# A change to a kernel

A Trainium2 kernel in raw Bass. Each change is traced through the code before it is run; then its result is given, and at the end why.

## The inputs

From the reference program:

~~~python
D_MODEL = 1024
BATCH = 1
SEQ = 256
DEPTH = 1
DEC_BATCH = 1
DEC_SEQ = 32
PAST_LEN = 512
CHUNK = 64
Q_BLOCK = 128
D_INNER = 2 * D_MODEL
SSM_HEAD_DIM = 64
SSM_HEADS = D_INNER // SSM_HEAD_DIM
SSM_GROUPS = 8
HEADS_PER_GROUP = SSM_HEADS // SSM_GROUPS
SSM_STATE = 128
CONV_WIDTH = 4
CONV_DIM = D_INNER + 2 * SSM_GROUPS * SSM_STATE
MLA_HEADS = 16
QK_NOPE = 128
QK_ROPE = 64
V_HEAD = 128
Q_RANK = 512
KV_RANK = 512
ROPE_THETA = 10000.0
ATTN_SCALE = (QK_NOPE + QK_ROPE) ** -0.5
D_FF = 4 * D_MODEL
RMS_EPS = 1e-6
LN_EPS = 1e-5
ALPHA = (2 * DEPTH) ** 0.25
BETA = (8 * DEPTH) ** -0.25
IN_SPLITS = [2 * D_MODEL,
             2 * D_MODEL + D_INNER,
             2 * D_MODEL + D_INNER + CONV_DIM,
             2 * D_MODEL + D_INNER + CONV_DIM + SSM_HEADS,
             2 * D_MODEL + D_INNER + CONV_DIM + SSM_HEADS + Q_RANK]
IN_COLS = 2 * D_MODEL + D_INNER + CONV_DIM + SSM_HEADS + Q_RANK + KV_RANK + QK_ROPE
~~~

The reference program's inputs, by name, type and shape:

~~~text
x_prompt: float32 [1, 256, 1024]
x_sample: float32 [1, 32, 1024]
cache_ckv: float32 [1, 1, 512, 512]
cache_kpe: float32 [1, 1, 512, 64]
state_ssm: float32 [1, 1, 32, 64, 128]
state_conv: float32 [1, 1, 3, 4096]
w_in: float32 [1, 1024, 9312]
b_gate: float32 [1, 2048]
conv_w: float32 [1, 4, 4096]
conv_b: float32 [1, 4096]
dt_bias: float32 [1, 32]
a_log: float32 [1, 32]
d_skip: float32 [1, 32]
ssm_norm_g: float32 [1, 2048]
w_ssm_proj: float32 [1, 2048, 1024]
q_norm_g: float32 [1, 512]
w_q_b: float32 [1, 512, 3072]
kv_norm_g: float32 [1, 512]
w_uk: float32 [1, 512, 16, 128]
w_uv: float32 [1, 512, 16, 128]
w_mla_proj: float32 [1, 2048, 1024]
w_out: float32 [1, 1024, 1024]
ln1_g: float32 [1, 1024]
ln1_b: float32 [1, 1024]
w_up: float32 [1, 1024, 4096]
w_down: float32 [1, 4096, 1024]
ln2_g: float32 [1, 1024]
ln2_b: float32 [1, 1024]
~~~

## The kernel

This version passes the check below. Parts that the changes do not touch are left out, as marked.

~~~python
from contextlib import ExitStack
import concourse.bass as bass
from concourse import mybir
F32 = mybir.dt.float32
F32R = mybir.dt.float32r
ALU = mybir.AluOpType
ACT = mybir.ActivationFunctionType
AX = mybir.AxisListType.X
P = 128
D_MODEL = 1024
SEQ, DEC_SEQ, PAST = 256, 32, 512
T = SEQ + DEC_SEQ
D_INNER = 2048
HEADS_SSM, GROUPS, STATE = 32, 8, 128
HPG = HEADS_SSM // GROUPS
CONV_DIM = D_INNER + 2 * GROUPS * STATE
# ... lines 17 to 19 left out
D_FF = 4096
SCALE = (NOPE + ROPE) ** -0.5
ALPHA = 2 ** 0.25
RMS_EPS, LN_EPS = 1e-6, 1e-5
CHUNK = 64
KB = D_MODEL // P
RB = RANK // P
XB = D_INNER // P
CB = CONV_DIM // P
FB = D_FF // P
# ... lines 30 to 38 left out
N_QKV = N_SSD + 4 * GROUPS
N_SSM = N_QKV + 2 * RB
N_ATT = N_SSM + 2 * KB
ATT_CHUNKS = 8
ROUNDS = HEADS // 4
N_MLA = N_ATT + ATT_CHUNKS * ROUNDS
N_OUT = N_MLA + 2 * KB
# ... lines 46 to 51 stand in the diff
V_SSMG = V_GATE + 2 * KB
V_QG = V_SSMG + XB
V_KVG = V_QG + RB
V_LN1G = V_KVG + RB
V_LN1B = V_LN1G + KB
V_LN2G = V_LN1B + KB
V_LN2B = V_LN2G + KB
# ... lines 59 to 61 left out
V_EPS = V_ALOG + 1
V_LNEPS = V_EPS + 1
V_ALL = V_LNEPS + 1
C_ID, C_ONE, C_TRI, C_MASK, C_COS, C_SIN, C_ALL = 0, 128, 416, 544, 928, 1216, 1504
# ... lines 66 to 69 left out
def chunk_order():
# ... lines 71 to 76 left out
    for g in range(GROUPS):
# ... lines 78 to 80 left out
    names += [("o", b) for b in range(KB)] + [("u", b) for b in range(FB)]
# ... lines 82 to 92 left out
def acc_turns(names):
    turns = {}
    for name in names:
        keys = [name]
        if name[0] == "qb":
            keys = [(*name, 0), (*name, 1)]
        elif name[0] in "msd" and name[2]:
            keys = []
        elif name[0] == "s" and name[1] < 4:
            keys = []
        for key in keys:
# ... lines 104 to 111 left out
def layer_program(nc, wst, xT, misc, vecs, consts, ukT, cacheT, cacheK, kpeT, stateS, stateC,
                  o_y, o_ckv, o_kpe, o_ssm, o_conv):
    ctx = ExitStack()
    with ctx:
        base = (nc.sbuf_base + 31) // 32 * 32
        end = [0]
        def at(name, shape, off, dt=F32):
            n = 4
            for s in shape[1:]:
                n *= s
            assert base + off + n <= nc.sbuf_usable_end, (name, off, n)
            end[0] = off + n
            return nc.alloc_sbuf_tensor_at(name, shape, dt, offset=base + off)
        def after(name, shape, dt=F32):
            return at(name, shape, (end[0] + 31) // 32 * 32, dt)
# ... lines 127 to 145 left out
        Z_XH = here()
# ... lines 147 to 154 left out
        Z_A = here()
# ... lines 156 to 181 left out
        qn4 = at("qn4", [P, 4, T], Z_B)
# ... lines 183 to 188 left out
        rope_t = at("rope_t", [P, 4, T], end[0] - 4 * 384 * 4)
        vh = at("vh", [P, 2, 4, VDIM], end[0] - 4 * T * 4 + 4 * 384 * 4)
        qlat = after("qlat", [P, RB, P])
        olat_l = at("olat_l", [P, RB, P], end[0] - RB * P * 4, F32R)
        ssc = after("ssc", [P, KEYS])
        olat_h = at("olat_h", [P, RB, P], end[0] - KEYS * 4, F32R)
        ssT = at("ssT", [P, 5, P], end[0] - RB * P * 4 + KEYS * 4)
# ... lines 196 to 198 left out
        o_h = at("o_h", [P, HEADS, T], Z_A, F32R)
# ... lines 200 to 214 left out
        ysb = after("ysb", [P, 2, T])
        sqs = after("sqs", [P, 2, T])
        yt = after("yt", [P, 2, T])
        rstd = after("rstd", [P, 2, T])
        tm = after("tm", [P, T])
# ... lines 220 to 239 stand in the diff
        ps_row = psum("ps_row", [P, 2, 512])
        ps_cb = psum("ps_cb", [P, 512])
        ps_tr = psum("ps_tr", [P, 512])
        ps_s = psum("ps_s", [P, 512])
        ps_ss = psum("ps_ss", [P, 512])
        ps_att = [ps_row[:, 0, :], ps_row[:, 1, :], ps_cb[:, :], ps_tr[:, :]]
        ident = con[:, C_ID:C_ID + P]
        ones = con[:, C_ONE:C_ONE + P]
# ... lines 248 to 252 left out
        def v1(c, n=1):
            return vec[:, c:c + n]
        def sem(name):
            return ctx.enter_context(nc.semaphore(name))
        def sems(*names):
            return [sem(n) for n in names]
        x_in0, x_in1, misc_in, vec_in, con_in, cst_in = sems(
            "x_in0", "x_in1", "misc_in", "vec_in", "con_in", "cst_in")
        split_hi, split_lo, chunk_used, xh_done, xl_done = sems(
            "split_hi", "split_lo", "chunk_used", "xh_done", "xl_done")
        xp_state, xp_saved, xp_zero, tap3_done, tap_chain, conv_done, silu_done = sems(
            "xp_state", "xp_saved", "xp_zero", "tap3_done", "tap_chain", "conv_done", "silu_done")
        misc_done, dt_pre, m_dve, m_act, acum_ready, acum_split, dend_ready, m_pe, tok_ready = sems(
            "misc_done", "dt_pre", "m_dve", "m_act", "acum_ready", "acum_split", "dend_ready", "m_pe", "tok_ready")
        krot_done, kab_done, kpe_out, setup_done = sems("krot_done", "kab_done", "kpe_out", "setup_done")
        lat_sq, lat_sum, lat_std, lat_rec, lat_n, lat_hi, lat_lo = sems(
            "lat_sq", "lat_sum", "lat_std", "lat_rec", "lat_n", "lat_hi", "lat_lo")
        ckv_out, conv_out, ck_pe, ck_cp, ckt_cp, cache_in, kall_in = sems(
            "ckv_out", "conv_out", "ck_pe", "ck_cp", "ckt_cp", "cache_in", "kall_in")
        half_done, rope_m, rope_done, qz_ready, qlat_done, qlat_cp = sems(
            "half_done", "rope_m", "rope_done", "qz_ready", "qlat_done", "qlat_cp")
        sc_done, sc_evac, stat_step, amax, samax, aexp, saexp, p_norm, s_norm = sems(
            "sc_done", "sc_evac", "stat_step", "amax", "samax", "aexp", "saexp", "p_norm", "s_norm")
        at_done, at_cp, ssc_done, st_done, st_cp, ol_done, ol_hi, ol_lo = sems(
            "at_done", "at_cp", "ssc_done", "st_done", "st_cp", "ol_done", "ol_hi", "ol_lo")
        v_ready, o_done, o_evac, os_evac, o_hi, o_lo = sems(
            "v_ready", "o_done", "o_evac", "os_evac", "o_hi", "o_lo")
        rows_made, rows_done, seg_sub, seg_done, erow_done, exp_done, cb_done, m_done, c_done = sems(
            "rows_made", "rows_done", "seg_sub", "seg_done", "erow_done", "exp_done", "cb_done", "m_done", "c_done")
        tr_done, tr_free, xdt_done, wx_done, sdec_done, y_done, y_free, yz_done = sems(
            "tr_done", "tr_free", "xdt_done", "wx_done", "sdec_done", "y_done", "y_free", "yz_done")
        s_done, s_ready, sq_done, ss_done, var_in, std_done, rstd_done, bc_done = sems(
            "s_done", "s_ready", "sq_done", "ss_done", "var_in", "std_done", "rstd_done", "bc_done")
# ... lines 286 to 294 stand in the diff
        state_in = [sem(f"state_in{i}") for i in range(2)]
        s_stored = [sem(f"s_stored{i}") for i in range(2)]
        side_in = [sem(f"side_in{i}") for i in range(2)]
        def wait_used(engine, name):
            engine.wait_ge(chunk_used, SEQ_OF[name] + 1)
        def wait_evac(engine, key):
            engine.wait_ge(acc_free[TURN_OF[key] % 2], TURN_OF[key] // 2 + 1)
        def acc_of(key):
            return ps_acc[:, TURN_OF[key] % 2, :]
        def acc_sem(key):
            return acc_free[TURN_OF[key] % 2]
# ... lines 306 to 308 left out
        def _(sp):
            def load(s):
                if s >= RING:
                    sp.wait_ge(chunk_used, s - RING + 1)
# ... lines 313 to 326 left out
            for q in range(4):
                sp.wait_ge(y_ready, 2 * q + 2)
                sp.dma_start(o_y[:, 2 * q:2 * q + 2, :], d2[:, 2 * q:2 * q + 2, :]).then_inc(y_out, 16)
# ... lines 330 to 333 left out
            for p in range(2):
                sp.wait_ge(s_stored[p], 16 * GROUPS // 2)
        @block.tensor
        def _(pe):
            def passes(out, w, wl, mh, ml, first, last):
                pe.matmul(out, w, mh, start=first, stop=False)
                pe.matmul(out, w, ml, start=False, stop=False)
                return pe.matmul(out, wl, mh, start=False, stop=last)
            def open_turn(key):
                if TURN_OF[key] >= 2:
                    pe.wait_ge(acc_sem(key), TURN_OF[key] // 2)
                return acc_of(key)
            def part(name, k, n=P):
                slot = SEQ_OF[name] % RING
                c = slice(k * n, (k + 1) * n)
                return whi[:, slot, c], wlo[:, slot, c]
# ... lines 350 to 353 left out
            def dense(name, out, rows=x_rows, k0=0, first=True, last=True):
                wait_split(name)
                for k in range(8):
                    mm = passes(out[:, 0:T], *part(name, k), *rows(k0 + k), first and k == 0, last and k == 7)
                return mm.then_inc(chunk_used, 1)
# ... lines 359 to 362 left out
            def lat_sums(j):
                pe.wait_ge(lat_sq, RB * j + RB)
                for k in range(RB):
                    mm = pe.matmul(ps_att[j][:, 0:T], ones, qksq[:, RB * j + k, :], start=k == 0, stop=k == RB - 1)
# ... lines 367 to 370 left out
            for k in range(KB):
                mm = pe.matmul(ps_ss[0:96, 0:T], wmisc[:, k, :], x0[:, k, :], start=k == 0, stop=k == KB - 1)
# ... lines 373 to 393 left out
            for k in range(RB):
                mm = pe.transpose(ps_s[0:DEC_SEQ, k * P:(k + 1) * P], ckvn[:, k, SEQ:T], ident)
            mm.then_inc(ck_pe, 1)
            def q_part(i, c):
                wait_split(("qb", i, c))
                for j in range(2):
                    out = open_turn(("qb", i, c, j))
                    for k in range(RB):
                        mm = passes(out[:, 0:T], *part(("qb", i, c), RB * j + k), q_h[:, k, :], q_l[:, k, :],
                                    k == 0, k == RB - 1)
                    mm.then_inc(chunk_used if j else half_done, 1)
            def k_part(i, c):
                wait_split(("k", i, c))
                out = open_turn(("k", i, c))
                for j in range(2):
                    for k in range(RB):
                        mm = passes(out[:, j * SEQ:(j + 1) * SEQ], *part(("k", i, c), RB * j + k),
                                    ckv_h[:, k, 0:SEQ], ckv_l[:, k, 0:SEQ], k == 0, k == RB - 1)
                mm.then_inc(chunk_used, 1)
            def v_part(i, c):
                wait_split(("v", i, c))
                out = open_turn(("v", i, c))
                for t in range(2):
                    f = slice(t * P, (t + 1) * P)
                    for k in range(RB):
                        hi, lo = part(("v", i, c), k, 2 * P)
                        acc = out[:, t * 2 * P:(t + 1) * 2 * P]
                        pe.matmul(acc, ckv_h[:, k, f], hi, start=k == 0, stop=False)
                        pe.matmul(acc, ckv_h[:, k, f], lo, start=False, stop=False)
                        mm = pe.matmul(acc, ckv_l[:, k, f], hi, start=False, stop=k == RB - 1)
                mm.then_inc(v_ready, 1)
            def q_latent(i, h4):
                wait_evac(pe, ("qb", i, h4 // 2, h4 % 2))
                pe.wait_ge(side_in[h4 % 2], 16 * (2 * i + h4 // 2 + 1))
                for c in range(RB):
                    mm = pe.matmul(ps_s[:, c * P + 32 * h4:c * P + 32 * h4 + 32], side[:, h4 % 2, c * P:(c + 1) * P],
# ... lines 430 to 432 left out
            def scores(i):
# ... lines 434 to 445 left out
                for h4 in range(4):
                    f = slice(32 * h4, 32 * h4 + 32)
                    for q0, k1, c in blocks:
                        for half in range(2):
                            mm = pe.matmul(ps_att[h4][:, c:c + k1], qrot[f, half, q0:q0 + P], kab[f, half, 0:k1],
# ... lines 451 to 556 left out
            def tokens(g, t):
# ... lines 558 to 563 left out
                for j, b in enumerate((2 * g, 2 * g + 1, XB + g)):
                    mm = pe.transpose(ps_tr[0:n, j * P:(j + 1) * P], xc[:, b, c0:c0 + n], ident)
# ... lines 566 to 574 left out
            def outputs(g):
# ... lines 576 to 580 left out
                for pair in range(2):
# ... lines 582 to 596 left out
                    for e in range(2):
                        h4, hc = feed(e)
                        mm = pe.matmul(target(e)[:, SEQ:T], xdt[0:DEC_SEQ, 2, hc], segs[:, h4, :],
# ... lines 600 to 613 left out
            def square_sums(g):
# ... lines 615 to 618 left out
                pe.matmul(ps_ss[:, 0:T], ones, sqs[:, 1, :], start=False, stop=True).then_inc(ss_done, 1)
# ... lines 620 to 625 left out
            for g in range(GROUPS):
                dense(("z", 2 * g), open_turn(("z", 2 * g)))
                pe.wait_ge(silu_done, XB + GROUPS + g + 1)
# ... lines 629 to 634 left out
                dense(("gm", g), open_turn(("gm", g)))
                outputs(g)
                states(g)
                if g >= 4:
                    pe.wait_ge(var_in, g)
                    spread(g - 4, ps_ss)
                pe.wait_ge(o_lo, ROUNDS)
                out = open_turn(("m", g, 0))
                dense(("m", g, 0), out, o_rows, 0, True, False)
                if g + 1 < GROUPS:
                    decay_rows(g + 1)
                dense(("m", g, 1), out, o_rows, 8, False, True)
# ... lines 647 to 653 left out
            pe.wait_ge(y_free, GROUPS)
            pe.wait_ge(m_done, GROUPS)
            pe.wait_ge(tr_free, 3 * GROUPS)
            for b in range(4):
                dense(("s", b, 0), ps_att[b], yn_rows, 0, True, False)
                if b == 1:
                    pe.wait_ge(var_in, GROUPS)
                    pe.wait_ge(s_ready, GROUPS)
                    spread(4, ps_ss)
                    spread(5, ps_s)
                elif b == 2:
                    pe.wait_ge(norm_t, 5)
                    spread(6, ps_ss)
                    pe.wait_ge(norm_t, 6)
                    spread(7, ps_s)
            for b in range(4):
                dense(("s", b, 1), ps_att[b], yn_rows, 8, False, True)
            for b in range(4, KB):
# ... lines 672 to 686 stand in the diff
                pe.wait_ge(mix_lo, k + 1)
# ... lines 688 to 707 stand in the diff
                return ff_h[:, k, :], ff_l[:, k, :]
            for b in range(KB):
# ... lines 710 to 718 stand in the diff
                if s < CHUNKS:
                    act.wait_ge(raw_loaded[s % RING], 16 * (s // RING + 1))
                    if s >= RING:
                        act.wait_ge(chunk_used, s - RING + 1)
                    act.copy(whi[:, s % RING, :], wraw[:, s % RING, :]).then_inc(split_hi, 1)
            def ahead(name):
                hi(SEQ_OF[name] + LEAD)
            def x_high(j):
                c = slice(4 * j, 4 * j + 4)
                act.copy(xh[:, c, :], x0[:, c, :]).then_inc(xh_done, 1)
# ... lines 729 to 735 left out
            def latent(name, j):
                wait_used(act, name)
                act.activation(qksq[:, j, :], acc_of(name)[:, 0:T], ACT.Square).then_inc(lat_sq, 1)
                act.copy(qk[:, j, :], acc_of(name)[:, 0:T]).then_inc(acc_sem(name), 1)
            def lat_root(j):
                act.wait_ge(vec_in, 16)
                act.wait_ge(lat_sum, j + 1)
                act.activation(rqk[:, j, :], ps_att[j][:, 0:T], ACT.Sqrt, scale=1.0 / RANK,
                               bias=v1(V_EPS)).then_inc(lat_std, 1)
            def lat_high(j):
                act.wait_ge(lat_n, j + 1)
                act.copy((ckv_h if j else q_h)[:], (ckvn if j else qn)[:]).then_inc(lat_hi, 1)
# ... lines 748 to 761 left out
            act.activation(dt_a[:], dt_a[:], ACT.Ln, bias=1.0).then_inc(m_act, 1)
# ... lines 763 to 765 left out
            def conv_in(b):
# ... lines 767 to 774 left out
                act.copy(xp[:, u, 4:260], acc_of(name)[:, 0:SEQ]).then_inc(acc_sem(name), 1)
                wait_evac(act, name)
                act.wait_ge(xp_state, b + 1)
                act.activation(cv[:, u, :], xp[:, u, 4:XW], ACT.Identity, bias=v1(V_CONVB + b),
                               scale=v1(V_CONVW + 3 * CB + b)).then_inc(tap3_done, 1)
# ... lines 780 to 789 left out
            act.activation(wend[:, 0:SEQ], acum[:, 0:SEQ], ACT.Exp, bias=acum[:, SEQ - 1:SEQ],
                           scale=-1.0).then_inc(m_act, 1)
            act.activation(wend[:, SEQ:T], acum[:, SEQ:T], ACT.Exp, bias=acum[:, T - 1:T],
                           scale=-1.0).then_inc(m_act, 1)
# ... lines 794 to 804 left out
            def q_copy(i, c, tile, b):
                for j in range(2):
                    key = ("qb", i, c, j)
# ... lines 808 to 820 left out
            def prob_exp(i):
                act.wait_ge(amax, i + 1)
                for h4 in range(4):
                    for q, (a, b) in enumerate(((0, P), (P, 384))):
                        e = act.activation(prob[:, h4, a:b], prob[:, h4, a:b], ACT.Exp,
                                           bias=stat[:, 1, 4 * q + h4:4 * q + h4 + 1],
# ... lines 827 to 895 left out
            def z_block(g, k):
                key = ("z", 2 * g + k)
# ... lines 898 to 901 left out
            def gate(key, out, col):
                wait_used(act, key)
                act.activation(out, acc_of(key)[:, 0:T], ACT.Tanh, bias=gbias[:, col:col + 1],
                               scale=0.5).then_inc(acc_sem(key), 1)
# ... lines 906 to 908 left out
            def variance(g):
                act.wait_ge(ss_done, g + 1)
                f = slice(32 * (g % 4), 32 * (g % 4) + 32)
                act.copy(rstd[f, g // 4, :], ps_ss[f, 0:T]).then_inc(var_in, 1)
            def roots(h):
                act.wait_ge(var_in, 4 * h + 4)
                act.activation(rstd[:, h, :], rstd[:, h, :], ACT.Sqrt, scale=1.0 / (2 * P),
                               bias=v1(V_EPS)).then_inc(std_done, 1)
            def norm_high(j):
                act.wait_ge(norm_t, j + 1)
                act.copy(yn[:, 2 * j:2 * j + 2, 0:T], yt[:]).then_inc(norm_h, 1)
            def o_high(r):
# ... lines 921 to 923 left out
                act.copy(o_h[:, f, :], o[:, f, :]).then_inc(o_hi, 1)
# ... lines 925 to 927 left out
            act.wait_ge(setup_done, 1)
            sample_decays(0)
            for g in range(GROUPS):
# ... lines 931 to 957 left out
                if g + 1 < GROUPS:
                    sample_decays(g + 1)
            def mix_high(b):
                act.wait_ge(mix_t, b + 1)
                act.activation(mix_h[:, b, :], mixt[:, b % 2, :], ACT.Identity, scale=0.5).then_inc(mix_hi, 1)
            ahead(("s", 0, 0))
            variance(GROUPS - 1)
# ... lines 965 to 973 left out
            act.activation(ax[:], ax[:], ACT.Identity, scale=ALPHA).then_inc(ax_done, 1)
# ... lines 975 to 977 left out
                    mix_high(b - 1)
            for b in range(4, KB):
                ahead(("s", b, 0))
                mix_high(b - 1)
# ... lines 982 to 1036 stand in the diff
            stt = dve.scalar_tensor_tensor
            tt = dve.tensor_tensor
            def lo(s):
                if s < CHUNKS:
                    dve.wait_ge(split_hi, s + 1)
                    tt(wlo[:, s % RING, :], wraw[:, s % RING, :], whi[:, s % RING, :].bitcast(F32),
                       ALU.subtract).then_inc(split_lo, 1)
            def ahead(name):
                lo(SEQ_OF[name] + LEAD)
            def x_low(j):
                c = slice(4 * j, 4 * j + 4)
                dve.wait_ge(xh_done, j + 1)
                tt(xl[:, c, :], x0[:, c, :], xh[:, c, :].bitcast(F32), ALU.subtract).then_inc(xl_done, 1)
# ... lines 1050 to 1055 left out
            count = [0]
            def link(ins):
                count[0] += 1
                ins.then_inc(m_dve, 1)
                dve.wait_ge(m_dve, count[0])
            def lat_norm(j):
                dve.wait_ge(lat_std, j + 1)
                dve.reciprocal(rqk[:, j, :], rqk[:, j, :]).then_inc(lat_rec, 1)
# ... lines 1064 to 1066 left out
                for k in range(RB):
                    y = stt((ckvn if j else qn)[:, k, :], qk[:, RB * j + k, :], v1((V_KVG if j else V_QG) + k),
                            rqk[:, j, :], ALU.mult, ALU.mult)
                y.then_inc(lat_n, 1)
            def lat_low(j):
                dve.wait_ge(lat_hi, j + 1)
                full, high, low = (ckvn, ckv_h, ckv_l) if j else (qn, q_h, q_l)
                tt(low[:], full[:], high[:].bitcast(F32), ALU.subtract).then_inc(lat_lo, 1)
            def conv(b):
                u = b % 2
                dve.wait_ge(tap3_done, b + 1)
                for tap in range(3):
                    if tap:
                        dve.wait_ge(tap_chain, 2 * b + tap)
                    stt(cv[:, u, :], xp[:, u, 1 + tap:1 + tap + CW], v1(V_CONVW + tap * CB + b), cv[:, u, :],
                        ALU.mult, ALU.add).then_inc(tap_chain if tap < 2 else conv_done, 1)
# ... lines 1083 to 1090 left out
            stt(dt_a[:], dt_r[:], -1.0, dt_r[:], ALU.mult, ALU.min).then_inc(dt_pre, 1)
# ... lines 1092 to 1096 left out
            tt(krot[:, 0, :], kt[:, 2, :], kt[:, 3, :], ALU.subtract).then_inc(krot_done, 1)
# ... lines 1098 to 1360 left out
            normed(4, ps_ss)
            norm_low(4)
            normed(5, ps_s)
            norm_low(5)
            ahead(("s", 3, 0))
            normed(6, ps_ss)
            norm_low(6)
            normed(7, ps_s)
            norm_low(7)
            def mixed(b):
                key = ("s", b, 0)
# ... lines 1372 to 1374 left out
                acc = ps_att[b] if b < 4 else acc_of(key)
                y = stt(mixt[:, b % 2, :], tz[:, b, :], 1.0, acc[:, 0:T], ALU.add, ALU.mult)
# ... lines 1377 to 1379 left out
                else:
                    y.then_inc(acc_sem(key), 1)
                    wait_evac(dve, key)
                tt(mixt[:, b % 2, :], mixt[:, b % 2, :], mixm[:, b, :], ALU.add).then_inc(mix_t, 1)
            def mix_low(b):
                dve.wait_ge(mix_hi, b + 1)
                stt(mix_l[:, b, :], mixt[:, b % 2, :], 0.5, mix_h[:, b, :].bitcast(F32), ALU.mult,
                    ALU.subtract).then_inc(mix_lo, 1)
            for b in range(4):
# ... lines 1389 to 1391 left out
                if b > 1:
                    mix_low(b - 2)
            for b in range(4, KB):
                ahead(("s", b, 0))
                mixed(b - 1)
# ... lines 1397 to 1487 stand in the diff
                pool.dma_start(kall[32 * q:32 * q + 32, :, 0:PAST], kpeT.rearrange("(a p) k -> p a k", a=2)
                               ).then_inc(kall_in, 16)
            def conv(b):
                u, name = b % 2, ("x", b)
# ... lines 1492 to 1528 left out
            for i in range(ROUNDS):
                pool.wait_ge(rope_done, i + 1)
                pool.wait_ge(setup_done, 1)
                if i:
                    pool.wait_ge(ssc_done, i)
                pool.tensor_tensor(qz[:], qrot[:, :, SEQ:T].unsqueeze(2).to_broadcast([P, 2, 4, DEC_SEQ]),
                                   hmask[:].unsqueeze(1).unsqueeze(3).to_broadcast([P, 2, 4, DEC_SEQ]), ALU.mult
# ... lines 1536 to 1545 left out
            def sample_rows(g):
                if g:
                    pool.wait_ge(rows_done, g)
                chosen = ident[0:HEADS_SSM, HPG * g:HPG * g + HPG].unsqueeze(2).to_broadcast(
                    [HEADS_SSM, HPG, DEC_SEQ])
                for out, src in ((rows_h, acum_h), (rows_l, acum_l)):
                    pool.tensor_tensor(out[:], src[:, SEQ:T].bitcast(F32).unsqueeze(1).to_broadcast(
# ... lines 1553 to 1563 left out
            for g in range(GROUPS):
                if g + 1 < GROUPS:
                    sample_rows(g + 1)
                if g and g + 1 < GROUPS:
                    state_load(g + 1)
                pool.wait_ge(s_ready, g + 1)
                pool.dma_start(o_ssm[:, g].rearrange("q p c -> p q c"), s_out[:, g % 2, :, :]
                               ).then_inc(s_stored[g % 2], 16)
            wait_used(pool, ("m", GROUPS - 1, 1))
# ... lines 1573 to 1616 stand in the diff
    con[:, C_ONE:C_TRI] = 1.0
    r = np.arange(P)
    con[:, C_TRI:C_TRI + P] = np.where(r[:, None] <= r[None, :], 0.0, -1e30)
    m = np.where(r[None, :] // CHUNK <= r[:, None] // CHUNK, 0.0, -1e30)
# ... lines 1621 to 1628 left out
def _layout(x, np):
# ... lines 1630 to 1637 left out
    c = [0, 2 * D_MODEL, 2 * D_MODEL + D_INNER]
# ... lines 1639 to 1643 left out
    parts.append(np.concatenate([zb.reshape(GROUPS, 2, P, CK), gb.reshape(GROUPS, 2, P, CK)], 1).reshape(-1, P, CK))
# ... lines 1645 to 1669 left out
    for col, name in ((V_CONVB, "conv_b"), (V_GATE, "b_gate"), (V_SSMG, "ssm_norm_g"), (V_QG, "q_norm_g"),
                      (V_KVG, "kv_norm_g"), (V_LN1G, "ln1_g"), (V_LN1B, "ln1_b"), (V_LN2G, "ln2_g"),
                      (V_LN2B, "ln2_b")):
# ... lines 1673 to 1711 left out
~~~

## The check

Each version is built for the chip and then run in the instruction-level simulator with its race detector on. The run must end, and the outputs must be finite and agree with the reference within bounds. A version can fail by a data race, a semaphore race, a deadlock, NaN or inf, wrong values, a read of memory that it has not written, or a refusal by the build. The simulator fills memory that was never written with NaN and refuses most reads of bytes that still belong to an earlier tile.

## Change 1, to the kernel above

~~~diff
--- before.py
+++ after.py
@@ -46,6 +46,7 @@
 N_UP = N_OUT + KB
 N_DOWN = N_UP + FB
 N_ALL = N_DOWN + 4 * KB
+E = T + 2
 V_CONVW = 0
 V_CONVB = V_CONVW + 4 * CB
 V_GATE = V_CONVB + CB
@@ -220,20 +221,23 @@
         mixt = after("mixt", [P, 2, T])
         mix_h = at("mix_h", [P, KB, T], Z_XH, F32R)
         mix_l = after("mix_l", [P, KB, T], F32R)
-        h_h = at("h_h", [P, KB, T], Z_XH, F32R)
-        h_l = after("h_l", [P, KB, T], F32R)
         ax = at("ax", [P, KB, T], Z_O)
         d1 = after("d1", [P, KB, T])
         d2 = at("d2", [P, KB, T], Z_O)
         ff_h = at("ff_h", [P, FB, T], Z_XC, F32R)
         assert end[0] <= Z_O
         ff_l = at("ff_l", [P, FB, T], Z_A, F32R)
-        sq = after("sq", [P, KB, T])
-        lnt = after("lnt", [P, 7, T])
+        e_h = after("e_h", [P, KB, E], F32R)
+        e_l = after("e_l", [P, KB, E], F32R)
+        lnt = after("lnt", [P, 2, 6, T])
         lxb = after("lxb", [P, 2, T])
         ff = after("ff", [P, 2, T])
         rl = after("rl", [P, 2, T])
+        ff_t = after("ff_t", [P, 2, T])
         lnb = after("lnb", [P, KB])
+        wb = after("wb", [P, 2])
+        sq1 = at("sq1", [P, KB, T], Z_A)
+        sq2 = at("sq2", [P, KB, T], Z_XH)
         def psum(name, shape):
             return ctx.enter_context(nc.psum_tensor(name, shape, F32))
         ps_acc = psum("ps_acc", [P, 2, 512])
@@ -286,9 +290,10 @@
         norm_t, norm_h, norm_lo = sems("norm_t", "norm_h", "norm_lo")
         mix_g, mix_t, mix_hi, mix_lo, ax_in, ax_done = sems(
             "mix_g", "mix_t", "mix_hi", "mix_lo", "ax_in", "ax_done")
-        ln_run, ln_sq, ln_pe, ln_d, ln_cm, ln_xb, ln_step, ln_std, ln_w, ln_z, h_hi, h_lo, ah_done = sems(
-            "ln_run", "ln_sq", "ln_pe", "ln_d", "ln_cm", "ln_xb", "ln_step", "ln_std", "ln_w", "ln_z", "h_hi", "h_lo",
-            "ah_done")
+        ln_run, ln_sq, ln_pe, ln_first, ln_cm, ln_xb, ln_step, ln_std, ln_w, ln_z = sems(
+            "ln_run", "ln_sq", "ln_pe", "ln_first", "ln_cm", "ln_xb", "ln_step", "ln_std", "ln_w", "ln_z")
+        gb_hi, gb_lo, e_hi, e_lo, u_moved, u_scaled, wb_done, rl_done, ah_w, ah_z, ah_done = sems(
+            "gb_hi", "gb_lo", "e_hi", "e_lo", "u_moved", "u_scaled", "wb_done", "rl_done", "ah_w", "ah_z", "ah_done")
         ff_sq, ff_hi, ff_lo, y_ready, y_out = sems("ff_sq", "ff_hi", "ff_lo", "y_ready", "y_out")
         raw_loaded = [sem(f"raw_loaded{i}") for i in range(RING)]
         acc_free = [sem(f"acc_free{i}") for i in range(2)]
@@ -672,15 +677,16 @@
                 out = open_turn(("s", b, 0))
                 dense(("s", b, 0), out, yn_rows, 0, True, False)
                 dense(("s", b, 1), out, yn_rows, 8, False, True)
-            def first_sum(n):
-                pe.wait_ge(ln_run, (3 + 2 + 6) * n + 3)
-                pe.matmul(ps_s[:, 0:T], ones, lnt[:, 1, :], start=True, stop=True).then_inc(ln_pe, 1)
-            def last_sums(n, d):
-                pe.wait_ge(ln_run, (3 + 2 + 6) * n + 11)
-                pe.matmul(ps_s[:, 0:T], ones, lnt[:, 2, :], start=True, stop=False)
-                pe.matmul(ps_ss[:, 0:T], ones, lnt[:, 3, :], start=True, stop=False)
+            def first_sum(n, d):
+                wait_evac(pe, ("d", 0, 0) if n else ("o", 0))
+                pe.matmul(ps_s[:, 0:T], ones, d[:, 0, :], start=True, stop=True).then_inc(ln_pe, 1)
+            def last_sums(n, d, sq):
                 wait_evac(pe, ("d", 7, 0) if n else ("o", 7))
+                pe.wait_ge(ln_run, 11 * n + 5)
+                pe.matmul(ps_s[:, 0:T], ones, lnt[:, n, 1, :], start=True, stop=False)
                 pe.matmul(ps_s[:, 0:T], ones, d[:, 7, :], start=False, stop=True).then_inc(ln_pe, 1)
+                pe.wait_ge(ln_run, 11 * n + 11)
+                pe.matmul(ps_ss[:, 0:T], ones, lnt[:, n, 2, :], start=True, stop=False)
                 pe.wait_ge(ln_sq, 8 * n + 8)
                 pe.matmul(ps_ss[:, 0:T], ones, sq[:, 7, :], start=False, stop=True).then_inc(ln_pe, 1)
             def mix_rows(k):
@@ -688,20 +694,22 @@
                 return mix_h[:, k, :], mix_l[:, k, :]
             for b in range(KB):
                 dense(("o", b), open_turn(("o", b)), mix_rows)
-                if b == 4:
-                    first_sum(0)
-            last_sums(0, d1)
-            for b in range(2):
+                if b == 1:
+                    first_sum(0, d1)
+            def up(b, first=False):
                 wait_split(("u", b))
-            out = [open_turn(("u", b)) for b in range(2)]
-            for k in range(KB):
-                pe.wait_ge(h_lo, k + 1)
-                for b in range(2):
-                    mm = passes(out[b][:, 0:T], *part(("u", b), k), h_h[:, k, :], h_l[:, k, :], k == 0, k == 7)
-                    if k == 7:
-                        mm.then_inc(chunk_used, 1)
-            for b in range(2, FB):
-                dense(("u", b), open_turn(("u", b)), lambda k: (h_h[:, k, :], h_l[:, k, :]))
+                out = open_turn(("u", b))
+                for k in range(KB):
+                    if first:
+                        pe.wait_ge(e_lo, k + 1)
+                    mm = passes(out[:, 0:E], *part(("u", b), k), e_h[:, k, :], e_l[:, k, :], k == 0, k == 7)
+                    if first and k == 4:
+                        last_sums(0, d1, sq1)
+                mm.then_inc(chunk_used, 1)
+            pe.wait_ge(gb_lo, 2)
+            up(0, True)
+            for b in range(1, FB):
+                up(b)
             def ff_rows(k):
                 if k % 8 == 0:
                     pe.wait_ge(ff_lo, k + 8)
@@ -710,9 +718,9 @@
                 out = open_turn(("d", b, 0))
                 for k in range(4):
                     dense(("d", b, k), out, ff_rows, 8 * k, k == 0, k == 3)
-                    if b == 4 and k == 0:
-                        first_sum(1)
-            last_sums(1, d2)
+                    if b == 1 and k == 0:
+                        first_sum(1, d2)
+            last_sums(1, d2, sq2)
         @block.scalar
         def _(act):
             def hi(s):
@@ -982,55 +990,62 @@
                 ahead(("s", b, 1))
             ahead(("o", 0))
             mix_high(KB - 1)
-            def ln_square(n, d, key, b0, count):
-                if count > 1:
-                    act.wait_ge(ln_d, n + 1)
+            def ln_square(n, d, sq, b):
+                if b:
+                    wait_evac(act, ("d", b, 0) if n else ("o", b))
                 else:
-                    wait_evac(act, key)
-                act.activation(sq[:, b0:b0 + count, :], d[:, b0:b0 + count, :], ACT.Square).then_inc(ln_sq, count)
+                    act.wait_ge(ln_first, n + 1)
+                act.activation(sq[:, b, :], d[:, b, :], ACT.Square).then_inc(ln_sq, 1)
             def ln_root(n):
-                act.wait_ge(ln_step, 5 * n + 3)
-                act.activation(lnt[:, 5, :], lnt[:, 5, :], ACT.Sqrt, bias=v1(V_LNEPS)).then_inc(ln_std, 1)
+                act.wait_ge(ln_step, 4 * n + 3)
+                act.activation(lnt[:, n, 4, :], lnt[:, n, 4, :], ACT.Sqrt, bias=v1(V_LNEPS)).then_inc(ln_std, 1)
+            def e_high(b):
+                act.activation(e_h[:, b, 0:T], d1[:, b, :], ACT.Identity, scale=v1(V_LN1G + b)).then_inc(e_hi, 1)
             for b in range(1, KB):
                 ahead(("o", b))
-                if b == 5:
-                    ln_square(0, d1, None, 0, 4)
-                elif b > 5:
-                    ln_square(0, d1, ("o", b - 2), b - 2, 1)
-            for b in (6, 7):
-                ln_square(0, d1, ("o", b), b, 1)
-            ln_root(0)
-            for b in range(KB):
-                act.wait_ge(ln_z, b + 1)
-                act.activation(h_h[:, b, :], d1[:, b, :], ACT.Identity, bias=v1(V_LN1B + b)).then_inc(h_hi, 1)
-            def ff_high(b):
+                if b == 1:
+                    act.wait_ge(s_stored[0], 16 * GROUPS // 2)
+                    act.wait_ge(s_stored[1], 16 * GROUPS // 2)
+                    act.copy(e_h[:, :, T:T + 1], v1(V_LN1G, KB).unsqueeze(2)).then_inc(gb_hi, 1)
+                    act.copy(e_h[:, :, T + 1:E], v1(V_LN1B, KB).unsqueeze(2)).then_inc(gb_hi, 1)
+                if b >= 2:
+                    ln_square(0, d1, sq1, b - 2)
+                    e_high(b - 2)
+            ln_square(0, d1, sq1, 6)
+            e_high(6)
+            ln_square(0, d1, sq1, 7)
+            e_high(7)
+            def activate(b):
+                act.wait_ge(u_scaled, b + 1)
+                act.wait_ge(wb_done, b + 1)
+                act.activation(rl[:, b % 2, :], rl[:, b % 2, :], ACT.Relu, bias=wb[:, b % 2:b % 2 + 1]).then_inc(rl_done, 1)
+                act.wait_ge(rl_done, b + 1)
+                if b >= 2:
+                    act.wait_ge(ff_lo, b - 1)
+                act.activation(ff[:, b % 2, :], rl[:, b % 2, :], ACT.Square).then_inc(ff_sq, 1)
                 act.wait_ge(ff_sq, b + 1)
                 act.copy(ff_h[:, b, :], ff[:, b % 2, :]).then_inc(ff_hi, 1)
             for b in range(FB):
                 ahead(("u", b))
-                wait_used(act, ("u", b))
-                if b >= 2:
-                    act.wait_ge(ff_sq, b - 1)
-                act.activation(rl[:, b % 2, :], acc_of(("u", b))[:, 0:T], ACT.Relu).then_inc(acc_sem(("u", b)), 1)
-                if b:
-                    ff_high(b - 1)
-                if b < KB:
-                    act.wait_ge(setup_done, 2)
-                    act.wait_ge(h_lo, b + 1)
-                    act.activation(d1[:, b, :], d1[:, b, :], ACT.Identity, scale=ALPHA,
-                                   bias=lnb[:, b:b + 1]).then_inc(ah_done, 1)
-            ff_high(FB - 1)
+                if b == 0:
+                    ln_root(0)
+                activate(b)
+            def residual(b):
+                act.wait_ge(ah_z, b + 1)
+                act.activation(d1[:, b, :], d1[:, b, :], ACT.Identity, scale=ALPHA, bias=lnb[:, b:b + 1]
+                               ).then_inc(ah_done, 1)
             for b in range(KB):
                 for k in range(4):
                     ahead(("d", b, k))
-                if b == 5:
-                    ln_square(1, d2, None, 0, 4)
-                if b >= 5:
-                    ln_square(1, d2, ("d", b - 1, 0), b - 1, 1)
-            ln_square(1, d2, ("d", 7, 0), 7, 1)
+                    if k == 1:
+                        residual(b)
+                    if k == 2 and b >= 2:
+                        ln_square(1, d2, sq2, b - 2)
+            ln_square(1, d2, sq2, 6)
+            ln_square(1, d2, sq2, 7)
             ln_root(1)
             for b in range(KB):
-                act.wait_ge(ln_z, KB + b + 1)
+                act.wait_ge(ln_z, b + 1)
                 act.activation(d2[:, b, :], d2[:, b, :], ACT.Identity, bias=v1(V_LN2B + b)).then_inc(y_ready, 1)
         @block.vector
         def _(dve):
@@ -1397,91 +1412,105 @@
                 mix_low(b - 2)
                 ahead(("s", b, 1))
             ahead(("o", 0))
+            mix_low(KB - 2)
             mixed(KB - 1)
-            mix_low(KB - 2)
             mix_low(KB - 1)
-            def out_key(n, b):
-                return ("d", b, 0) if n else ("o", b)
             def block_sum(n, src, d, b):
-                key = out_key(n, b)
-                if b >= 4:
-                    dve.wait_ge(ln_cm, n + 1)
-                    tt(lxb[:, b % 2, :], src[:, b, :], lnt[:, 0, :], ALU.subtract).then_inc(ln_xb, 1)
-                    dve.wait_ge(ln_xb, 4 * n + b - 3)
-                wait_used(dve, ("d", b, 3) if n else ("o", b))
-                tt(d[:, b, :], lxb[:, b % 2, :] if b >= 4 else src[:, b, :], acc_of(key)[:, 0:T], ALU.add
+                key = ("d", b, 0) if n else ("o", b)
+                if b:
+                    tt(lxb[:, b % 2, :], src[:, b, :], lnt[:, n, 0, :], ALU.subtract).then_inc(ln_xb, 1)
+                    dve.wait_ge(ln_xb, 7 * n + b)
+                wait_used(dve, ("d", b, 3) if n else key)
+                tt(d[:, b, :], lxb[:, b % 2, :] if b else src[:, b, :], acc_of(key)[:, 0:T], ALU.add
                    ).then_inc(acc_sem(key), 1)
             def centre(n, d):
                 dve.wait_ge(ln_pe, 3 * n + 1)
-                dve.tensor_scalar(lnt[:, 0, :], ps_s[:, 0:T], 1.0 / 512, None, ALU.mult).then_inc(ln_cm, 1)
+                dve.tensor_scalar(lnt[:, n, 0, :], ps_s[:, 0:T], 1.0 / P, None, ALU.mult).then_inc(ln_cm, 1)
                 dve.wait_ge(ln_cm, n + 1)
-                dve.wait_ge(ln_run, 11 * n + 3)
-                tt(d[:, 0:4, :], d[:, 0:4, :], lnt[:, 0, :].unsqueeze(1).to_broadcast([P, 4, T]), ALU.subtract
-                   ).then_inc(ln_d, 1)
-            def moments(n, d):
+                tt(d[:, 0, :], d[:, 0, :], lnt[:, n, 0, :], ALU.subtract).then_inc(ln_first, 1)
+            def variance(n):
                 dve.wait_ge(ln_pe, 3 * n + 2)
-                dve.tensor_scalar(lnt[:, 4, :], ps_s[:, 0:T], 1.0 / D_MODEL, None, ALU.mult).then_inc(ln_step, 1)
-                dve.wait_ge(ln_step, 5 * n + 1)
-                stt(lnt[:, 6, :], lnt[:, 4, :], -1.0, lnt[:, 4, :], ALU.mult, ALU.mult).then_inc(ln_step, 1)
+                dve.tensor_scalar(lnt[:, n, 3, :], ps_s[:, 0:T], -1.0 / D_MODEL, None, ALU.mult).then_inc(ln_step, 1)
+                dve.wait_ge(ln_step, 4 * n + 1)
+                stt(lnt[:, n, 5, :], lnt[:, n, 3, :], -1.0, lnt[:, n, 3, :], ALU.mult, ALU.mult).then_inc(ln_step, 1)
                 dve.wait_ge(ln_pe, 3 * n + 3)
-                dve.wait_ge(ln_step, 5 * n + 2)
-                stt(lnt[:, 5, :], ps_ss[:, 0:T], 1.0 / D_MODEL, lnt[:, 6, :], ALU.mult, ALU.add).then_inc(ln_step, 1)
-                dve.wait_ge(ln_sq, 8 * n + 8)
-                tt(d[:, 0:2, :], d[:, 0:2, :], lnt[:, 4, :].unsqueeze(1).to_broadcast([P, 2, T]), ALU.subtract
-                   ).then_inc(ln_step, 1)
+                dve.wait_ge(ln_step, 4 * n + 2)
+                stt(lnt[:, n, 4, :], ps_ss[:, 0:T], 1.0 / D_MODEL, lnt[:, n, 5, :], ALU.mult, ALU.add
+                    ).then_inc(ln_step, 1)
+            def inverse(n):
                 dve.wait_ge(ln_std, n + 1)
-                dve.reciprocal(lnt[:, 6, :], lnt[:, 5, :]).then_inc(ln_step, 1)
-                dve.wait_ge(ln_step, 5 * n + 5)
-            def scaled(n, d, b, col):
-                if b >= 2:
-                    dve.wait_ge(ln_w, 6 * n + b - 1)
-                stt(d[:, b, :], d[:, b, :], v1(col + b), lnt[:, 6, :], ALU.mult, ALU.mult).then_inc(ln_z, 1)
-            def h_low(b):
-                dve.wait_ge(h_hi, b + 1)
-                stt(h_l[:, b, :], d1[:, b, :], v1(V_LN1B + b), h_h[:, b, :].bitcast(F32), ALU.add,
-                    ALU.subtract).then_inc(h_lo, 1)
+                dve.reciprocal(lnt[:, n, 5, :], lnt[:, n, 4, :]).then_inc(ln_step, 1)
+                dve.wait_ge(ln_step, 4 * n + 4)
+            def e_low(b):
+                dve.wait_ge(e_hi, b + 1)
+                stt(e_l[:, b, 0:T], d1[:, b, :], v1(V_LN1G + b), e_h[:, b, 0:T].bitcast(F32), ALU.mult,
+                    ALU.subtract).then_inc(e_lo, 1)
             for p in range(2):
                 dve.wait_ge(s_stored[p], 16 * GROUPS // 2)
             dve.tensor_scalar(lnb[:], v1(V_LN1B, KB), ALPHA, None, ALU.mult).then_inc(setup_done, 1)
             dve.wait_ge(ax_done, 1)
             for b in range(1, KB):
                 ahead(("o", b))
-                if b == 5:
+                if b == 2:
                     centre(0, d1)
+                    dve.wait_ge(gb_hi, 2)
+                    tt(e_l[:, :, T:T + 1], v1(V_LN1G, KB).unsqueeze(2), e_h[:, :, T:T + 1].bitcast(F32),
+                       ALU.subtract).then_inc(gb_lo, 1)
+                    tt(e_l[:, :, T + 1:E], v1(V_LN1B, KB).unsqueeze(2), e_h[:, :, T + 1:E].bitcast(F32),
+                       ALU.subtract).then_inc(gb_lo, 1)
                 block_sum(0, ax, d1, b - 1)
+                if b >= 3:
+                    e_low(b - 3)
             block_sum(0, ax, d1, KB - 1)
-            moments(0, d1)
-            scaled(0, d1, 0, V_LN1G)
-            for b in range(1, KB):
-                scaled(0, d1, b, V_LN1G)
-                h_low(b - 1)
-            h_low(KB - 1)
+            for b in range(5, KB):
+                e_low(b)
+            def placed(b):
+                key = ("u", b)
+                wait_used(dve, key)
+                if b >= 2:
+                    dve.wait_ge(ff_hi, b - 1)
+                acc = acc_of(key)
+                dve.tensor_copy(wb[:, b % 2:b % 2 + 1], acc[:, T + 1:E]).then_inc(wb_done, 1)
+                stt(ff_t[:, b % 2, :], lnt[:, 0, 3, :], acc[:, T:T + 1], acc[:, 0:T], ALU.mult, ALU.add
+                    ).then_inc(acc_sem(key), 1)
+                wait_evac(dve, key)
+                tt(rl[:, b % 2, :], ff_t[:, b % 2, :], lnt[:, 0, 5, :], ALU.mult).then_inc(u_scaled, 1)
             def ff_low(b):
                 dve.wait_ge(ff_hi, b + 1)
                 tt(ff_l[:, b, :], ff[:, b % 2, :], ff_h[:, b, :].bitcast(F32), ALU.subtract).then_inc(ff_lo, 1)
             for b in range(FB):
-                key = ("u", b)
-                ahead(key)
-                wait_evac(dve, key)
-                if b >= 2:
-                    dve.wait_ge(ff_lo, b - 1)
-                tt(ff[:, b % 2, :], rl[:, b % 2, :], rl[:, b % 2, :], ALU.mult).then_inc(ff_sq, 1)
+                ahead(("u", b))
+                if b == 0:
+                    variance(0)
+                    inverse(0)
+                placed(b)
                 if b:
                     ff_low(b - 1)
             ff_low(FB - 1)
+            def residual(b):
+                tt(d1[:, b, :], d1[:, b, :], lnt[:, 0, 3, :], ALU.add).then_inc(ah_w, 1)
+                dve.wait_ge(ah_w, b + 1)
+                stt(d1[:, b, :], d1[:, b, :], v1(V_LN1G + b), lnt[:, 0, 5, :], ALU.mult, ALU.mult).then_inc(ah_z, 1)
             for b in range(KB):
                 for k in range(4):
                     ahead(("d", b, k))
-                    if b and k == 0:
-                        dve.wait_ge(ah_done, b)
-                        block_sum(1, d1, d2, b - 1)
-                    if b == 4 and k == 1:
+                    if k == 0:
+                        residual(b)
+                        if b:
+                            dve.wait_ge(ah_done, b)
+                            block_sum(1, d1, d2, b - 1)
+                    if b == 1 and k == 1:
                         centre(1, d2)
             dve.wait_ge(ah_done, KB)
             block_sum(1, d1, d2, KB - 1)
-            moments(1, d2)
+            variance(1)
+            dve.wait_ge(ln_sq, 16)
+            tt(d2[:, 0:2, :], d2[:, 0:2, :], lnt[:, 1, 3, :].unsqueeze(1).to_broadcast([P, 2, T]), ALU.add
+               ).then_inc(ln_w, 1)
+            inverse(1)
             for b in range(KB):
-                scaled(1, d2, b, V_LN2G)
+                dve.wait_ge(ln_w, max(b, 1))
+                stt(d2[:, b, :], d2[:, b, :], v1(V_LN2G + b), lnt[:, 1, 5, :], ALU.mult, ALU.mult).then_inc(ln_z, 1)
         @block.gpsimd
         def _(pool):
             for q in range(4):
@@ -1573,44 +1602,32 @@
             pool.dma_start(ax[:], xT).then_inc(ax_in, 16)
             def add(out, a, b):
                 pool.tensor_tensor(out, a, b, ALU.add).then_inc(ln_run, 1)
-            def norm_runs(n, d, keys):
-                run, moved, squared = lnt[:, 1, :], lnt[:, 2, :], lnt[:, 3, :]
+            def norm_runs(n, d, sq, keys):
+                moved, squared = lnt[:, n, 1, :], lnt[:, n, 2, :]
                 first = 11 * n
-                wait_evac(pool, keys[0])
                 wait_evac(pool, keys[1])
-                add(run, d[:, 0, :], d[:, 1, :])
-                for b in (2, 3):
+                wait_evac(pool, keys[2])
+                add(moved, d[:, 1, :], d[:, 2, :])
+                pool.wait_ge(ln_sq, 8 * n + 2)
+                add(squared, sq[:, 0, :], sq[:, 1, :])
+                pool.wait_ge(ln_sq, 8 * n + 3)
+                pool.wait_ge(ln_run, first + 2)
+                add(squared, squared, sq[:, 2, :])
+                for b in range(3, KB - 1):
                     wait_evac(pool, keys[b])
-                    pool.wait_ge(ln_run, first + b - 1)
-                    add(run, run, d[:, b, :])
-                pool.wait_ge(ln_sq, 8 * n + 4)
-                add(squared, sq[:, 0, :], sq[:, 1, :])
-                for b in (2, 3):
-                    pool.wait_ge(ln_run, first + 2 + b)
+                    pool.wait_ge(ln_run, first + 2 * b - 4)
+                    add(moved, moved, d[:, b, :])
+                    pool.wait_ge(ln_sq, 8 * n + b + 1)
+                    pool.wait_ge(ln_run, first + 2 * b - 3)
                     add(squared, squared, sq[:, b, :])
-                pool.wait_ge(ln_sq, 8 * n + 5)
-                pool.wait_ge(ln_run, first + 6)
-                add(squared, squared, sq[:, 4, :])
-                wait_evac(pool, keys[4])
-                wait_evac(pool, keys[5])
-                add(moved, d[:, 4, :], d[:, 5, :])
-                pool.wait_ge(ln_sq, 8 * n + 6)
-                pool.wait_ge(ln_run, first + 7)
-                add(squared, squared, sq[:, 5, :])
-                wait_evac(pool, keys[6])
-                pool.wait_ge(ln_run, first + 8)
-                add(moved, moved, d[:, 6, :])
-                pool.wait_ge(ln_sq, 8 * n + 7)
-                pool.wait_ge(ln_run, first + 9)
-                add(squared, squared, sq[:, 6, :])
-                pool.wait_ge(ln_step, 5 * n + 1)
-                pool.wait_ge(ln_sq, 8 * n + 8)
-                for b in range(2, KB):
-                    pool.tensor_tensor(d[:, b, :], d[:, b, :], lnt[:, 4, :], ALU.subtract).then_inc(ln_w, 1)
             for p in range(2):
                 pool.wait_ge(s_stored[p], 16 * GROUPS // 2)
-            norm_runs(0, d1, [("o", b) for b in range(KB)])
-            norm_runs(1, d2, [("d", b, 0) for b in range(KB)])
+            norm_runs(0, d1, sq1, [("o", b) for b in range(KB)])
+            norm_runs(1, d2, sq2, [("d", b, 0) for b in range(KB)])
+            pool.wait_ge(ln_step, 4 + 1)
+            pool.wait_ge(ln_sq, 16)
+            for b in range(2, KB):
+                pool.tensor_tensor(d2[:, b, :], d2[:, b, :], lnt[:, 1, 3, :], ALU.add).then_inc(ln_w, 1)
 def _constants(np):
     con = np.zeros((P, C_ALL), np.float32)
     con[:, C_ID:C_ID + P] = np.eye(P)
~~~

### Trace

1. The diff in order.
- Constants: `E = T + 2` = 290.
- SBUF: `h_h`, `h_l`, `sq` go. `e_h`, `e_l` [P, 8, 290], `lnt` [P, 2, 6, T], `ff_t`, `wb`, `sq1` at `Z_A` and `sq2` at `Z_XH` come.
- Semaphores: `ln_first`, `gb_hi/lo`, `e_hi/lo`, `u_scaled`, `wb_done`, `rl_done`, `ah_w`, `ah_z` are new.
- PE: `first_sum` runs after block 1, `last_sums` is split and moved into `up(0, True)` after k == 4, and `up` uses 290 columns.
- ACT: one square per block, `e_high`, `activate`, `residual`.
- DVE: `block_sum` centres from b = 1; `variance`, `inverse`, `e_low`, `placed`, `residual` are new or reworked.
- Pool: `norm_runs` is reordered, alternating `moved` and `squared`; the d2 mean subtraction follows it.

2. Algebra. `placed` forms `(acc - mean * acc[:, T]) * rstd`, and ACT adds `wb` = column T+1 before Relu. Columns T and T+1 hold gamma and beta, so this equals the up projection of the normalised rows. `lnt[:, n, 3]` is -mean and `lnt[:, n, 5]` is first -mean squared, then 1/std. Closed.

3. Does omitting block 0 from `moved` lose part of the mean? `centre` subtracts `ps_s / P`, the mean over the 128 partitions of block 0, so that block's partition sum becomes 0 apart from rounding. Blocks 1 to 7 have the same shift taken off through `lxb`. The squares include block 0. Closed.

4. Space and shape. A 290-column output takes 1160 bytes of a 2048-byte bank. In the printed allocations after `ff_l`, 9216 + 8064 bytes go and 18560 + 13824 + 2304 + 8 come, about 17 KB of growth. The base of the zone and the usable end are not printed, so no total can be formed.

5. Operands. The `stt` in `placed` takes `lnt` from SBUF, a [P, 1] PSUM scalar, and one PSUM tensor. The Trainium skill's PSUM page limits VectorE to one PSUM tensor input and says pointer scalars do not count. Legal.

6. Pool adds in `norm_runs`, n = 0, by hand. Add 1: `add(moved, d[:, 1, :], d[:, 2, :])`. Adds 2 and 3: `squared`. For b = 3: `moved` is add 4, `squared` add 5. b = 4: adds 6 and 7. b = 5: adds 8 and 9. b = 6: `moved` is add 10, `squared` add 11. The total of 11 matches `first = 11 * n`. Pool's own waits `first + 2*b - 4` are 2, 4, 6, 8; the preceding `moved` adds are 1, 4, 6, 8. The `squared` waits 3, 5, 7, 9 match adds 3, 5, 7, 9. Pool internally is ordered.

7. PE side of the same counter. `last_sums` has `pe.wait_ge(ln_run, 11 * n + 5)` and then `pe.matmul(ps_s[:, 0:T], ones, lnt[:, n, 1, :], start=True, stop=False)`. `lnt[:, n, 1, :]` is `moved`. At `ln_run` = 5 it contains d1 + d2 + d3 only; adds 6, 8 and 10 still write it. Does any other wait place PE after add 10? Five would be enough if the five `moved` adds were issued first, but the loop interleaves them with `squared`.

8. Other routes to an order. The wait before it is `wait_evac(pe, ("o", 7))`, incremented by DVE's `block_sum(0, ax, d1, 7)`. That block sum waits on `ln_xb`, `chunk_used` and, earlier, `ln_cm`/`ln_pe`. `up` also waits on `e_lo` up to 5, which depends on `e_hi` from ACT; ACT waits on accumulator evacuation and `ln_first`. The `gb_lo` wait depends on `gb_hi` and `s_stored`. None of these is an increment made after a Pool add on `ln_run`. `pe.wait_ge(ln_run, 11 * n + 11)` is placed after the matmul. So Pool adds 6, 8, 10 and PE's read of `lnt[:, 0, 1, :]` are unordered. It is a read against in-place writes on SBUF by two engines. In the same way n = 1 waits for 16 while the last `moved` add is 21.

9. Could timing hide it? Add 10 waits for `ln_run` 8 and for evacuation of ("o", 6), and Pool must also pass the `ln_sq` waits. PE may well arrive later, since it computes block 7 and part of `up(0)`, but that is duration, not an order. An early arrival would give a mean missing some of blocks 4 to 6.

10. Deadlock. DVE's `centre(0)` at b = 2 needs `ln_pe` 1, given after `dense(("o", 1))` and evacuation of ("o", 0), which DVE performed at b = 1. `e_low(0)` at b = 3 needs ACT `e_high(0)` at its b = 2, which needs `ln_first` 1 from `centre`. `up(0)` reaches `last_sums` with `e_lo` 5; ln_run 11 needs `ln_sq` 7, from ACT's trailing calls. No circle in the printed lines.

11. Overlays. `sq1` shares `Z_A` with `ff_l`. `ff_low(0)` follows `inverse(0)`, whose chain includes `ln_pe` 3, given after `ln_run` 11 and after PE's read of `sq[:, 7, :]`. Closed. The residual writes to `d1` come after the same chain. Closed.

12. `activate` and `placed` slots, b = 2: DVE waits `ff_hi` 1, after ACT's Relu and Square of b = 0 read `wb` and `rl` slot 0. ACT waits `ff_lo` 1 before rewriting `ff` slot 0. At b = 31 the waits are 30 and 30. Closed.

13. `ln_w` has two incrementing engines: DVE once, Pool six times. Could `dve.wait_ge(ln_w, 1)` be met by Pool's first increment in place of DVE's own? Between them stands `inverse(1)`, whose reciprocal is queued behind the DVE add and waited for with `ln_step` 8; the Trainium skill's TensorE page calls DVE's queue strict FIFO, though it does not say completion of the add is thereby signalled. This lies at the kernel's end, long after step 8 for n = 0, so it ranks second.

14. Weighing. The unordered read in step 8 exists on every schedule: the threshold 5 does not cover adds 6, 8 and 10, and nothing else orders PE behind them. Wrong values are possible from the same place, but the access pair itself is the earlier complaint of a race detector. The shared `ln_w` comes later and is less certain. The forecast is a data race on `lnt[:, 0, 1, :]` between Pool's `moved` adds and PE's matmul in `last_sums`.

Verdict before the run: it fails with a data race (chance of passing: 4 in 100).

### Result

The version failed with a data race.

~~~text
RaceCondition: Single-core race (core 0)
READ(lnt_143) without proper synchronization with prior op WRITE(lnt_143) which is Pool instruction #148, but this READ is only synchronized with Pool instructions through #143.
Prior Instruction I-11171 :  PL TensorTensor wait:S[ln_run]>=8 out=[dt.float32@lnt_143_set+288:[[3456, 128], [1, 288]]] in=[dt.float32@lnt_143_set+288:[[3456, 128], [1, 288]], dt.float32@d1_137_set+1728:[[2304, 128], [1, 288]]] op=AluOpType.add  update:S[ln_run]++1
Current Instruction I-5642 :  PE Matmult wait:S[ln_run]>=5 out=[dt.float32@ps_s_set:[[512, 128], [1, 288]]] in=[dt.float32@lnt_143_set+288:[[3456, 128], [1, 288]], dt.float32@con_53_set+128:[[1504, 128], [1, 128]]] start_tensor_calc=True stop_tensor_calc=False tile_size=(128, 128) tile_position=(0, 0) 
~~~

## Trying a fix

Steps 6 to 8 found this fault: PE's wait `ln_run` >= 5 covers Pool only through #143, while Pool #148, the add waiting for `ln_run` >= 8, still writes `lnt[:, 0, 1, :]`. PE must wait for add 10, and for 21 when n is 1. Step 13's shared `ln_w` is mended too.

~~~diff
--- before.py
+++ after.py
@@ -683,5 +683,5 @@
             def last_sums(n, d, sq):
                 wait_evac(pe, ("d", 7, 0) if n else ("o", 7))
-                pe.wait_ge(ln_run, 11 * n + 5)
+                pe.wait_ge(ln_run, 11 * n + 10)
                 pe.matmul(ps_s[:, 0:T], ones, lnt[:, n, 1, :], start=True, stop=False)
                 pe.matmul(ps_s[:, 0:T], ones, d[:, 7, :], start=False, stop=True).then_inc(ln_pe, 1)
@@ -1507,8 +1507,10 @@
             dve.wait_ge(ln_sq, 16)
             tt(d2[:, 0:2, :], d2[:, 0:2, :], lnt[:, 1, 3, :].unsqueeze(1).to_broadcast([P, 2, T]), ALU.add
-               ).then_inc(ln_w, 1)
+               ).then_inc(ln_first, 1)
             inverse(1)
+            dve.wait_ge(ln_first, 3)
             for b in range(KB):
-                dve.wait_ge(ln_w, max(b, 1))
+                if b >= 2:
+                    dve.wait_ge(ln_w, b - 1)
                 stt(d2[:, b, :], d2[:, b, :], v1(V_LN2G + b), lnt[:, 1, 5, :], ALU.mult, ALU.mult).then_inc(ln_z, 1)
         @block.gpsimd
~~~

Count 10 includes the last `moved` add, and PE already waits for 11 right after, so no new circle arises. `ln_first` gets its third increment from the same engine as the other two, and `ln_w` is left to Pool's six adds, which the waits 1 to 6 match. The remaining risk is a second fault that the first hid, chiefly the new tiles placed over regions whose users stand in left-out lines. Chance of passing: 77 in 100.

The patched version passed the check.

The patch cures the fault: the threshold 10, or 21 for n = 1, reaches the last `moved` add and leaves add 11 to the second wait. Sharing the counter also puts `squared` adds 7 and 9 before the first matmul, and no part of the change is lost. The run confirms all hunks together, not the `ln_w` and `ln_first` hunks alone, and the patched version was not run on a chip. Issuing the `moved` adds first was another place to mend.

## Why change 1 failed

The message gives the deciding rule: a read must be synchronised with every prior write of the row, so where nothing else orders the two, as here, a threshold on a shared counter has to reach the last add that rewrites it before the read. Before the change, `last_sums` also read accumulated rows, but only after `(3 + 2 + 6) * n + 11`, the full count.

A chip would be exposed too. The Trainium skill's architecture page calls unsynchronised concurrent access a real hazard, and an early PE read would give a mean that lacks late blocks. Whether timing would hide that is not run.

The trace in hindsight. Steps 6 to 8 decided it and hold. Step 4 left the space total open because the zone bases and usable end are not printed; this version reached the simulator, so the build had room. Step 13's doubt, `ln_w` raised by both DVE and Pool, was not reached by the failing run. An increment that a wait did not count is safe if it is ordered after the wait or after the increments counted. Pool's first increment waits for `ln_step` 5 and `ln_sq` 16, and neither places it after DVE's add or after DVE's wait for 1. In the patched version DVE's add raises `ln_first`, and `ln_w` belongs to Pool alone. Whether the checker would have objected to the shared form is not run.

To carry over. When accumulations that share one completion semaphore are interleaved or reordered, number every increment again and check that each consumer's threshold reaches the last write that its read must see, unless another wait already orders the two.
